# A change to a kernel

A Trainium2 kernel in Tile. Each change is traced through the code before it is run; then its result is given, and at the end why.

## The inputs

From the reference program:

~~~python
D_MODEL = 2048
BATCH = 1
SEQ = 512
DEPTH = 1
CHUNK = 64
N_MIXERS = 2
N_RWKV = (DEPTH + N_MIXERS - 1) // N_MIXERS
N_MAMBA = DEPTH // N_MIXERS
RWKV_HEAD = 64
RWKV_HEADS = D_MODEL // RWKV_HEAD
LORA_DECAY = 96
LORA_ICLR = 96
LORA_VALUE = 64
LORA_GATE = 256
GN_EPS = 64e-5
SSM_INNER = 2 * D_MODEL
SSM_HEAD = 64
SSM_HEADS = SSM_INNER // SSM_HEAD
SSM_GROUPS = 8
SSM_HPG = SSM_HEADS // SSM_GROUPS
SSM_STATE = 128
SSM_CONV = 4
SSM_BC = SSM_GROUPS * SSM_STATE
SSM_CONV_DIM = SSM_INNER + 2 * SSM_BC
SSM_PROJ = SSM_INNER + SSM_CONV_DIM + SSM_HEADS
FFN_HIDDEN = 5504
FFN_CONV = 3
RMS_EPS = 1e-6
N_MOD = 6
kernel_name = "rwkv7_mamba2_convffn_sandwich_adaln_trunk"
~~~

The reference program's inputs, by name, type and shape:

~~~text
x: float32 [1, 512, 2048]
c: float32 [1, 2048]
ada_w: float32 [2048, 12288]
ada_b: float32 [12288]
ada_table: float32 [1, 12288]
norm_mix_pre: float32 [1, 2048]
norm_mix_post: float32 [1, 2048]
norm_ffn_pre: float32 [1, 2048]
norm_ffn_post: float32 [1, 2048]
rwkv_mu: float32 [1, 6, 2048]
rwkv_w_rkv: float32 [1, 3, 2048, 2048]
rwkv_w0: float32 [1, 2048]
rwkv_w1: float32 [1, 2048, 96]
rwkv_w2: float32 [1, 96, 2048]
rwkv_a0: float32 [1, 2048]
rwkv_a1: float32 [1, 2048, 96]
rwkv_a2: float32 [1, 96, 2048]
rwkv_v0: float32 [0, 2048]
rwkv_v1: float32 [0, 2048, 64]
rwkv_v2: float32 [0, 64, 2048]
rwkv_g1: float32 [1, 2048, 256]
rwkv_g2: float32 [1, 256, 2048]
rwkv_k_k: float32 [1, 2048]
rwkv_k_a: float32 [1, 2048]
rwkv_r_k: float32 [1, 32, 64]
rwkv_ln_w: float32 [1, 2048]
rwkv_ln_b: float32 [1, 2048]
rwkv_w_o: float32 [1, 2048, 2048]
ssm_w_in: float32 [0, 2048, 10304]
ssm_conv_w: float32 [0, 4, 6144]
ssm_conv_b: float32 [0, 6144]
ssm_dt_bias: float32 [0, 64]
ssm_a_log: float32 [0, 64]
ssm_d: float32 [0, 64]
ssm_norm: float32 [0, 4096]
ssm_w_out: float32 [0, 4096, 2048]
ffn_w_in: float32 [1, 2048, 11008]
ffn_conv_w: float32 [1, 3, 11008]
ffn_conv_b: float32 [1, 11008]
ffn_w_out: float32 [1, 5504, 2048]
~~~

## The kernel

This version passes the check below. Parts that the changes do not touch are left out, as marked.

~~~python
from contextlib import ExitStack
import numpy as np
import concourse.bacc as bacc
import concourse.bass as bass
import concourse.tile as tile
from concourse import mybir
from concourse.bass_utils import run_bass_kernel_spmd
F32 = mybir.dt.float32
F32R = mybir.dt.float32r
AF = mybir.ActivationFunctionType
ALU = mybir.AluOpType
T = 512
P = 128
HD = 64
NC = T // HD
CH = 8
KAPPA = float(np.exp(-0.5))
RMS_EPS = 1e-6
GN_EPS = 64e-5
VEC_D = ["b0", "b1", "b2", "b3", "b4", "b5", "t0", "t1", "t2", "t3", "t4", "t5", "npre", "npost", "fpre", "fpost",
         "mu0", "mu1", "mu2", "mu3", "mu4", "mu5", "w0", "a0", "kk", "ka", "rk", "lnw", "lnb", "c"]
VI = {n: i for i, n in enumerate(VEC_D)}
class Cfg:
    def __init__(self, D, F, LW, LA, LG):
        self.D, self.F, self.LW, self.LA, self.LG = D, F, LW, LA, LG
        self.KT = D // P
        self.FT = F // P
        self.GT = LG // P
        self.units = plan(self)
        self.nchunks = -(-len(self.units) // CH)
def out_passes(kt):
    sizes = []
    while kt:
        s = 8 if kt >= 10 else (6 if kt >= 8 else min(kt, 2))
        sizes.append(s)
        kt -= s
    return sizes
def plan(g):
    KT, FT, GT = g.KT, g.FT, g.GT
    u = []
    nv0 = min(3, KT - 2) if KT > 2 else 0
    for kt in range(KT):
        u += [("w1", kt, 0), ("a1", kt, 0)] + [("g1", kt, j) for j in range(GT)]
# ... lines 44 to 55 left out
        if b:
            u += [("g2", j, b - 1) for j in range(GT)]
    u += [("g2", j, KT - 1) for j in range(GT)]
    u += [("wo", kt, b) for kt in range(KT) for b in (0, 1)]
    for b in range(2, KT):
        u += [("wo", kt, b) for kt in range(KT)]
    nf = min(2, FT)
    u += [("fi", kt, q * FT + j) for kt in range(KT) for j in range(nf) for q in (0, 1)]
    for j in range(nf, FT):
        u += [("fi", kt, q * FT + j) for q in (0, 1) for kt in range(KT)]
    b0 = 0
    for n in out_passes(KT):
        u += [("fo", f, b) for f in range(FT) for b in range(b0, b0 + n)]
        b0 += n
    return u
def consts():
    i = np.arange(P)
    col = {}
    parts = []
    def add(name, a):
        col[name] = (sum(p.shape[1] for p in parts), a.shape[1])
        parts.append(a.astype(np.float32))
    h, m = i // HD, i % HD
    j = np.arange(HD)
    add("id64", (m[:, None] == j[None]).astype(np.float32))
    add("bo", (h[:, None] == h[None]).astype(np.float32))
    add("bo64", (h[:, None] == h[None]) / 64.0)
    add("cen", np.eye(P) - (h[:, None] == h[None]) / 64.0)
    strict = (j[None] < m[:, None]).astype(np.float32)
    add("m1", np.concatenate([strict, np.ones((P, HD)), strict], 1))
    incl = (m[:, None] <= j[None]).astype(np.float32)
    one = np.ones((P, HD), np.float32)
    hA = (h == 0)[:, None]
    add("m2", np.concatenate([np.where(hA, one, incl), np.where(hA, incl, one)], 1))
    add("mq", np.concatenate([np.where(hA, one, incl), np.where(hA, incl, one)], 1))
    sc = np.ones((P, T), np.float32)
    sc[:, ::HD] = 0
    add("scan", sc)
    add("sel", (i % 32 == 0).astype(np.float32)[:, None])
    return np.concatenate(parts, 1), col
CONST, CCOL = consts()
def body(ctx, tc, g, ap):
    nc = tc.nc
    KT, FT, GT, D = g.KT, g.FT, g.GT, g.D
    V, S, G, PE = nc.vector, nc.scalar, nc.gpsimd, nc.tensor
    PSUM, DRAM = bass.MemoryType.PSUM, bass.MemoryType.DRAM
    cp = ctx.enter_context(tc.tile_pool(name="cp", bufs=1))
    wp = ctx.enter_context(tc.tile_pool(name="wp", bufs=1))
    pp = ctx.enter_context(tc.tile_pool(name="pp", bufs=1, space=PSUM))
    dp = ctx.enter_context(tc.tile_pool(name="dp", bufs=1, space=DRAM))
    def bank(i, shape=(P, T)):
        return pp.tile(list(shape), F32, tag=f"b{i}", name=f"bk{i}")
    def dram(name, shape):
        return dp.tile(list(shape), F32, tag=name, name=name)
    vec = cp.tile([P, len(VEC_D), KT], F32, name="vec")
    S.dma_start(vec, ap["vec"])
    fvec = cp.tile([P, 4, 2 * FT], F32, name="fvec")
    S.dma_start(fvec, ap["fvec"])
    ones = cp.tile([P, P], F32, name="ones")
    V.memset(ones, 1.0)
    def vc(name, kt):
        return vec[:, VI[name], kt:kt + 1]
    eps_r = cp.tile([P, 1], F32, name="eps_r")
    V.memset(eps_r, RMS_EPS)
    eps_g = cp.tile([P, 1], F32, name="eps_g")
    V.memset(eps_g, GN_EPS)
    bt = cp.tile([P, 6, KT], F32, name="bt")
    V.tensor_tensor(bt, vec[:, 0:6, :], vec[:, 6:12, :], ALU.add)
    oka = cp.tile([P, KT], F32, name="oka")
    V.tensor_scalar(oka, vec[:, VI["ka"], :], -1.0, 1.0, ALU.mult, ALU.add)
    csig = cp.tile([P, KT], F32, name="csig")
    S.activation(csig, vec[:, VI["c"], :], AF.Sigmoid)
    cs = cp.tile([P, KT], F32, name="cs")
    V.tensor_tensor(cs, csig, vec[:, VI["c"], :], ALU.mult)
    shm = cp.tile([P, KT], F32, name="shm")
    sm = cp.tile([P, KT], F32, name="sm")
    mods = {q: cp.tile([P, KT], F32, name=f"mod{q}") for q in (2, 3, 4, 5)}
    wst = {"load": 0, "split": 0, "use": 0, "raw": {}, "half": {}}
    def w_load():
        c = wst["load"]
        if c >= g.nchunks:
            return
        r = wp.tile([P, CH * P], F32, tag="wr", name="wr", bufs=3)
        nc.sync.dma_start(r, ap["w"][c])
        wst["raw"][c] = r
        wst["load"] = c + 1
    def w_split():
        h = wst["split"]
        c, o = h // 2, (h % 2) * (CH // 2) * P
        if c >= g.nchunks:
            return
        n = CH // 2 * P
        r = wst["raw"][c][:, o:o + n]
        hi = wp.tile([P, n], F32R, tag="wh", name="wh", bufs=4)
        lo = wp.tile([P, n], F32R, tag="wl", name="wl", bufs=4)
        S.copy(hi, r)
        V.tensor_tensor(lo, r, hi.bitcast(F32), ALU.subtract)
        wst["half"][h] = (hi, lo)
        wst["split"] = h + 1
    def unit(*key):
        i = wst["use"]
        assert g.units[i] == key, (i, g.units[i], key)
        h = i // (CH // 2)
        while wst["load"] < min(g.nchunks, h // 2 + 3):
            w_load()
        while wst["split"] <= min(2 * g.nchunks - 1, h + 2):
            w_split()
        hi, lo = wst["half"][h]
        o = (i % (CH // 2)) * P
        wst["use"] = i + 1
        return hi[:, o:o + P], lo[:, o:o + P]
    sides, fast, urgent = [], [], []
    nt = [0]
    def tick():
        nt[0] += 1
        for s in list(sides):
            for _ in range(2 if s in fast and nt[0] % 2 else 1):
                if s in urgent:
                    with tc.high_priority(HURRY):
                        end = next(s, "end")
                else:
                    end = next(s, "end")
                if end == "end":
                    sides.remove(s)
                    break
    def drain(*gens):
        while any(s in sides for s in gens):
            tick()
    def mm3(out, key, x, start, stop, m=P, kp=P):
        wh, wl = unit(*key)
        xh, xl = x
        PE.matmul(out, wh[0:kp, 0:m], xh[0:kp], start=start, stop=False)
        PE.matmul(out, wh[0:kp, 0:m], xl[0:kp], start=False, stop=False)
        PE.matmul(out, wl[0:kp, 0:m], xh[0:kp], start=False, stop=stop)
        tick()
    def split(pool, src, tag, bufs, parts=P, tagl=None):
        hi = pool.tile([P, T], F32R, tag=tag + "h", name=tag + "h", bufs=bufs)
        lo = pool.tile([P, T], F32R, tag=tag + "l", name=tag + "l", bufs=bufs)
        S.copy(hi[0:parts], src)
        V.tensor_tensor(lo[0:parts], src, hi[0:parts].bitcast(F32), ALU.subtract)
        return hi, lo
    def rstd(pool, acc, b, name):
        ps = bank(b)
        PE.matmul(ps, ones, acc, start=True, stop=True)
        return rstd_of(pool, ps, name)
    def rstd_of(pool, ps, name):
        r = pool.tile([P, T], F32, tag=name, name=name)
        S.activation(r, ps, AF.Ln, bias=eps_r, scale=1.0 / D)
        S.activation(r, r, AF.Exp, scale=-0.5)
        return r
    def exps(after, *acts):
        with tc.issue_after(after.ins):
            last = S.preload_act_table_set("natural_log_exp_and_others")
        for a in acts:
            with tc.issue_after(last.ins):
                last = S.activation(*a[0], **a[1])
        return last
    HURRY = 300
    XB = KT + 1
    xp = ctx.enter_context(tc.tile_pool(name="xp", bufs=1))
    early = ExitStack()
    kp_ = early.enter_context(tc.tile_pool(name="kcp", bufs=1))
    cst = kp_.tile([P, CONST.shape[1]], F32, name="cst")
    S.dma_start(cst, ap["cst"])
    def K(name):
        o, n = CCOL[name]
        return cst[:, o:o + n]
    lp = early.enter_context(tc.tile_pool(name="lp", bufs=1))
    d_th, d_al = dram("d_th", (P, T)), dram("d_al", (P, T))
    d_sg = [dram(f"d_sg{j}", (P, T)) for j in range(GT)]
    d_xk = [dram(f"d_xk{i}", (P, T)) for i in range(KT)]
    d_xr = [dram(f"d_xr{i}", (P, T)) for i in range(KT)]
    d_v = [dram(f"d_v{i}", (P, T)) for i in range(KT)]
    d_vt = [dram(f"d_vt{i}", (T, P)) for i in range(KT)]
    d_y = [dram(f"d_y{i}", (P, T)) for i in range(KT)]
    d_x1 = [dram(f"d_x1{i}", (P, T)) for i in range(KT)]
    hp_stack = ExitStack()
    hp = hp_stack.enter_context(tc.tile_pool(name="hp", bufs=1))
    h_t = [hp.tile([P, T + 1], F32, tag=f"h{k}", name=f"h{k}") for k in range(KT)]
    s1 = ExitStack()
    sp = s1.enter_context(tc.tile_pool(name="sp", bufs=1))
    crep = sp.tile([P, KT, 32], F32, name="crep")
    V.tensor_copy(crep, cs.unsqueeze(2).to_broadcast([P, KT, 32]))
    ada_q = {}
    def ada_load(kt):
        if kt < KT:
            hs = []
            hk = -(-KT // 2)
            for q in range(0, KT, hk):
                t = sp.tile([P, hk, 2 * P], F32, tag="ada", name="ada", bufs=3)
                n = min(hk, KT - q)
                nc.sync.dma_start(t[:, 0:n], ap["ada1"][kt, :, q:q + n])
                hs += [t[:, i] for i in range(n)]
            ada_q[kt] = hs
    acc = sp.tile([P, T], F32, name="acc")
    for kt in range(KT):
        nc.sync.dma_start(h_t[kt][:, 1:T + 1], ap["xT"][kt])
    ada_load(0)
    ada_load(1)
    for kt in range(KT):
# ... lines 256 to 258 left out
        else:
            sq = sp.tile([P, T], F32, tag="xn", name="sq", bufs=3)
            S.activation(sq, xt, AF.Square)
            V.tensor_tensor(acc, acc, sq, ALU.add)
    rs1 = rstd(sp, acc, 0, "rs1")
    def gemv(kt):
        if kt >= KT:
            return
        ps = bank(7)
        rows = ada_q.pop(kt)
        for q in range(KT):
            j = q % 4
            PE.matmul(ps[32 * j:32 * j + 32, 0:2 * P], crep[:, q], rows[q], start=q < 4, stop=q >= KT - 4)
        ev = sp.tile([P, 2 * P], F32, tag="ev", name="ev", bufs=2)
        n = min(4, KT) * 32
        S.copy(ev[0:n], ps[0:n, 0:2 * P])
        ada_q[("ev", kt)] = (ev, n)
    def gsel(kt):
        if kt >= KT:
            return
        ev, n = ada_q.pop(("ev", kt))
        ps = bank(7)
        for q in range(2):
            PE.matmul(ps[:, q:q + 1], ev[0:n, q * P:(q + 1) * P], K("sel")[0:n], start=True, stop=True)
        V.tensor_tensor(shm[:, kt:kt + 1], ps[:, 0:1], bt[:, 0, kt:kt + 1], ALU.add)
        V.tensor_tensor(sm[:, kt:kt + 1], ps[:, 1:2], bt[:, 1, kt:kt + 1], ALU.add)
        V.tensor_scalar(sm[:, kt:kt + 1], sm[:, kt:kt + 1], 1.0, vc("npre", kt), ALU.add, ALU.mult)
    def hslot():
        return (xp.tile([P, T], F32R, tag="xh", name="xh", bufs=XB), xp.tile([P, T], F32R, tag="xl", name="xl", bufs=XB))
    def split_to(hl, src):
        S.copy(hl[0], src)
        V.tensor_tensor(hl[1], src, hl[0].bitcast(F32), ALU.subtract)
        return hl
# ... lines 292 to 296 left out
    def pre(kt):
        if kt >= KT:
            return
        h = h_t[kt]
        xn = sp.tile([P, T], F32, tag="xn", name="xn", bufs=3)
        G.tensor_tensor(xn, h[:, 1:T + 1], rs1, ALU.mult)
        V.memset(h[:, 0:1], 0.0)
        S.activation(h[:, 1:T + 1], xn, AF.Identity, bias=shm[:, kt:kt + 1], scale=sm[:, kt:kt + 1])
        xxs[kt] = sp.tile([P, T], F32, tag="xx", name="xx", bufs=2)
        G.tensor_tensor(xxs[kt], h[:, 0:T], h[:, 1:T + 1], ALU.subtract)
# ... lines 307 to 311 left out
    for kt in range(KT):
# ... lines 313 to 315 left out
        def mixed(m):
            t = sp.tile([P, T], F32, tag="xm", name="xm", bufs=4)
            V.scalar_tensor_tensor(t, xx, vc(f"mu{m}", kt), h[:, 1:T + 1], ALU.mult, ALU.add)
            return t
# ... lines 320 to 332 left out
    for src, n, fn, dst in [(lbank[0], g.LW, AF.Tanh, d_th), (lbank[1], g.LA, AF.Copy, d_al)] + [
            (lbank[2 + j], P, AF.Sigmoid, d_sg[j]) for j in range(GT)]:
        t = sp.tile([P, T], F32, tag="xm", name="lr", bufs=4)
# ... lines 336 to 338 left out
    def ada_jobs(pool, vis, bk, pace, KS=2):
        QC = min(512, D)
        nb = QC // P
        todo = [(vi, q, k0) for vi in vis for q in range(D // QC) for k0 in range(0, KT, KS)]
        got = {}
        done = []
        def fetch(i):
            if i < len(todo):
                vi, q, k0 = todo[i]
                got[i] = pool.tile([P, KS, QC], F32, tag="js", name="js", bufs=2)
                nc.sync.dma_start(got[i], ap["ada2"][vi - 2, q, :, k0:k0 + KS])
        def finish():
            vi, q, a = done.pop()
            ps = bank(bk)
            for b in range(nb):
                PE.matmul(ps[:, b:b + 1], a[:, b * P:(b + 1) * P], ones[:, 0:1], start=True, stop=True)
            V.tensor_tensor(mods[vi][:, q * nb:(q + 1) * nb], ps[:, 0:nb], bt[:, vi, q * nb:(q + 1) * nb], ALU.add)
        fetch(0)
        fetch(1)
        yield
        t = 0
        for n, (vi, q, k0) in enumerate(todo):
            if k0 == 0:
                a = pool.tile([P, QC], F32, tag="ja", name="ja", bufs=1)
            w = got.pop(n)
            for i in range(KS):
                k = k0 + i
                if k == 0:
                    V.tensor_scalar(a, w[:, i], cs[:, k:k + 1], None, ALU.mult)
                else:
                    V.scalar_tensor_tensor(a, w[:, i], cs[:, k:k + 1], a, ALU.mult, ALU.add)
                if i == KS - 1:
                    fetch(n + 2)
                if k0 >= KT // 2 and done:
                    finish()
                t += 1
                yield
                if t % pace[0] < pace[1]:
                    yield
            if k0 + KS >= KT:
                done.append((vi, q, a))
        for _ in range(6):
            yield
        finish()
    vp_stack = ExitStack()
    vp = vp_stack.enter_context(tc.tile_pool(name="vp", bufs=1))
    def v_out(ps, b):
        vs = vp.tile([P, T], F32, tag="vs", name="vs", bufs=2)
        S.copy(vs, ps)
        G.dma_start(d_v[b], vs)
        yield
        tp = bank(2 + b % 2)
        for q in range(T // P):
            PE.matmul(tp[:, q * P:(q + 1) * P], vs[:, q * P:(q + 1) * P], K("cen"), start=True, stop=True)
        vt = vp.tile([P, T // P, P], F32, tag="vt", name="vt", bufs=2)
        V.tensor_copy(vt, tp.rearrange("p (q c) -> p q c", c=P))
        G.dma_start(d_vt[b].rearrange("(q p) c -> p q c", p=P), vt)
        yield
    def x_rest():
        for kt in range(KT):
            h = h_t[kt]
            xx = vp.tile([P, T], F32, tag="xx", name="xx", bufs=2)
            V.tensor_tensor(xx, h[:, 0:T], h[:, 1:T + 1], ALU.subtract)
            for m, d in ((1, d_xk), (0, d_xr)):
                t = vp.tile([P, T], F32, tag=f"xm{m}", name="xm", bufs=2)
                V.scalar_tensor_tensor(t, xx, vc(f"mu{m}", kt), h[:, 1:T + 1], ALU.mult, ALU.add)
                G.dma_start(d[kt], t)
                yield
    xrest = x_rest()
    sides.append(xrest)
    jobs = ada_jobs(vp, (4,), 7, (4, 1), 1)
# ... lines 410 to 413 left out
    def kinner(name, b, x, ps):
        for kt in range(KT):
            mm3(ps, (name, kt, b), x[kt], kt == 0, kt == KT - 1)
        return ps
# ... lines 418 to 426 left out
    def next_x(dst, x, kt):
        t = lp.tile([P, T], F32, tag="rl", name="rl", bufs=3)
        nc.sync.dma_start(t, dst[kt])
        x[kt] = split_to(hslot(), t)
    def kouter(name, blocks, banks, x, after=None):
        ps = [bank(b) for b in banks]
        for kt in range(KT):
            for i, b in enumerate(blocks):
                mm3(ps[i], (name, kt, b), x[kt], kt == 0, kt == KT - 1)
            if after:
                after(kt)
        return ps
# ... lines 439 to 444 left out
        for _ in o:
# ... lines 446 to 449 left out
    lop = early.enter_context(tc.tile_pool(name="lop", bufs=1))
    ip = early.enter_context(tc.tile_pool(name="ip", bufs=1))
    ss_stack = ExitStack()
    pool_of = [ss_stack.enter_context(tc.tile_pool(name="scn1", bufs=1))]
    def c2(tag, bufs=1, shape=(P, NC, HD)):
        return pool_of[0].tile(list(shape), F32, tag=tag, name=tag, bufs=bufs)
    BND = [c2(f"bnd{i}", 1, (P, NC, 3, HD)) for i in range(2)]
    AB = c2("Ab", 1, (P, NC, P))
# ... lines 458 to 461 left out
    def lora_load(name, d, n):
        t = lp.tile([P, T], F32, tag="rl", name="rl", bufs=3)
        nc.sync.dma_start(t[0:n], d[0:n])
        lor[name] = split(lop, t[0:n], "lo" + name[-1], 1, n)
    lora_load("w0", d_th, g.LW)
    lora_load("w1", d_al, g.LA)
    d_bnd = [dram(f"d_bnd{i}", (P, NC, 3, HD)) for i in range(KT)]
# ... lines 469 to 471 left out
    BP = 4 if KT % 4 == 0 else 2
    NB = KT // BP
    BLK = BP * 32
    d_tn = [dram(f"d_tn{i}", (BP, 2, 2, NC, 32, 32)) for i in range(NB)]
    d_tt = [dram(f"d_tt{i}", (BP, 2, 2, NC, 32, 32)) for i in range(NB)]
    HV = (slice(0, HD), slice(HD, P))
    def flat(t):
        return t.rearrange("p c i -> p (c i)")
    def stage1(p, kps, zps):
        kf = kps
        sw = c2("sw")
        S.activation(flat(sw), zps[0], AF.Sigmoid, bias=vc("w0", p))
        a = c2("a")
        S.activation(flat(a), zps[1], AF.Sigmoid, bias=vc("a0", p))
        sq = c2("sq")
# ... lines 487 to 492 left out
        E = c2("v", 2, (P, NC, HD + 1))
# ... lines 494 to 503 left out
        S.activation(rs, rs, AF.Exp, scale=-0.5)
        kp = c2("kp")
# ... lines 506 to 512 left out
        for i, hv in enumerate(HV):
            V.tensor_tensor(bnd[hv, :, 2 - 2 * i], kp[hv], Ei[hv], ALU.mult)
        yield
        for i, hv in enumerate(HV):
            V.scalar_tensor_tensor(AB[hv, :, HD - i * HD:P - i * HD], kk[hv], -1.0, E[hv, :, 0:HD], ALU.mult, ALU.mult)
        b = c2("cs")
        V.tensor_tensor(flat(b), flat(kk), flat(a), ALU.mult)
        for i, hv in enumerate(HV):
            V.tensor_tensor(bnd[hv, :, 2 * i], b[hv], Ei[hv], ALU.mult)
        G.dma_start(d_bnd[p], bnd)
        yield
        gs = c2("big", 1, (P, NC, 3 * HD))
        for c0 in range(0, NC, 2):
            gp = bank(5 + (c0 // 2) % 2, (P, 2, 3 * HD))
            for c in (c0, c0 + 1):
                PE.matmul(gp[:, c - c0], AB[:, c], bnd[:, c].rearrange("p s i -> p (s i)"), start=True, stop=True)
            V.tensor_tensor(gs[:, c0:c0 + 2], gp, K("m1").unsqueeze(1).to_broadcast([P, 2, 3 * HD]), ALU.mult)
            yield
        G.dma_start(d_gs[p], gs)
        yield
    def inverse(n):
        A = ip.tile([P, 32, 32], F32, tag="ia", name="ia")
        X = ip.tile([P, 32, 32], F32, tag="ix", name="ix")
        t = ip.tile([P, 32 * 8 + 16], F32, tag="it", name="it")
        for _ in range(8):
            yield
        for q in range(BP):
            for h in range(2):
                for d in range(2):
                    o = ((q * 2 + h) * 2 + d) * NC
                    f = 2 * HD * (1 - h) + d * 32
                    src = d_gs[n * BP + q][h * HD + d * 32:h * HD + d * 32 + 32, :, f:f + 32]
                    nc.sync.dma_start(A[o:o + NC], src.rearrange("t c j -> c t j"))
            yield
        V.memset(X[0:BLK], 0.0)
        Xf = X.rearrange("p i j -> p (i j)")
        V.memset(Xf[0:BLK, 0:1024:33], 1.0)
        for _ in range(8):
            yield
        for j in range(31):
            m, w = 31 - j, j + 1
            tv = t[0:BLK, 0:m * w].rearrange("p (i q) -> p i q", q=w)
            V.tensor_tensor(tv, A[0:BLK, j + 1:32, j:j + 1].to_broadcast([BLK, m, w]),
                            X[0:BLK, j:j + 1, 0:w].to_broadcast([BLK, m, w]), ALU.mult)
            V.tensor_tensor(X[0:BLK, j + 1:32, 0:w], X[0:BLK, j + 1:32, 0:w], tv, ALU.add)
            yield
# ... lines 559 to 563 left out
    def load_a(p):
        n, q = p // BP, p % BP
        rhs = c2("rhs", 1, (P, NC, P))
        ab = c2("sw", 1, (P, NC, 32))
        for i, hv in enumerate(HV):
            nc.sync.dma_start(rhs[hv], d_gs[p][hv, :, HD * i:HD * i + P])
            o = 2 * HD * (1 - i)
            nc.sync.dma_start(ab[i * HD + 32:i * HD + 64], d_gs[p][i * HD + 32:i * HD + 64, :, o:o + 32])
        tn = c2("tn", 1, (P, NC, 32))
        for h in range(2):
            nc.sync.dma_start(tn[h * HD:h * HD + 32], d_tn[n][q, h, 0].rearrange("c i j -> i c j"))
            for d in range(2):
                o = h * HD + d * 32
                nc.sync.dma_start(TT[o:o + 32, :, o:o + 32], d_tt[n][q, h, d].rearrange("c i j -> i c j"))
        return rhs, ab, tn
    def load_b(p):
        for i, hv in enumerate(HV):
            nc.sync.dma_start(BH[hv, :, HD - i * HD:P - i * HD], d_bnd[p][hv, :, 2 * i])
        E = c2("Ei")
        nc.sync.dma_start(E, d_e[p])
        kp = c2("kp")
        nc.sync.dma_start(kp, d_kp[p])
        sv = c2("sv", 1, (P, NC, 2, HD))
        vt = d_vt[p].rearrange("(c t) (h i) -> h t c i", t=HD, i=HD)
        nc.sync.dma_start(sv[HD:P, :, 0], vt[0])
        nc.sync.dma_start(sv[0:HD, :, 1], vt[1])
        return E, kp, sv
    def solve(p):
        rhs, ab, tn = ld_a.pop(p)
        up = bank(3, (P, NC, 32))
        us = c2("us", 1, (P, NC, 32))
        for c in range(NC):
            for h in range(2):
                lo = slice(h * HD + 32, h * HD + 64)
                PE.matmul(up[h * HD:h * HD + 32, c], ab[lo, c], TT[lo, c, lo], start=True, stop=True)
        S.copy(us[0:32], up[0:32])
        V.tensor_copy(us[64:96], up[64:96])
        yield
        yield
        wz = bank(3, (P, NC, 32))
        for c in range(NC):
            for h in range(2):
                hi = slice(h * HD, h * HD + 32)
                PE.matmul(wz[hi, c], tn[hi, c], us[hi, c], start=True, stop=True)
        S.copy(TT[0:32, :, 32:64], wz[0:32])
        V.tensor_copy(TT[64:96, :, 96:128], wz[64:96])
        yield
        yield
        for c0 in (0, 4):
            hb = bank(3, (P, 4, P))
            for c in range(c0, c0 + 4):
                PE.matmul(hb[:, c - c0], TT[:, c], rhs[:, c], start=True, stop=True)
            S.copy(LH[0][HV[1], c0:c0 + 4], hb[HV[1]])
            V.tensor_copy(LH[1][HV[0], c0:c0 + 4], hb[HV[0]])
            yield
        if p + 1 < KT:
            ld_a[p + 1] = load_a(p + 1)
    def stage2(p, rsb):
        E, kp, sv = ld_b.pop(p)
        v = c2("v")
        nc.sync.dma_start(v, d_v[p])
        el = c2("el", 1, (P, NC))
        V.tensor_copy(el, E[:, :, HD - 1])
        for i, hv in enumerate(HV):
            V.tensor_tensor(RI[hv, i], rsb[hv], E[hv], ALU.mult)
            S.copy(RH[i][hv, i], RI[hv, i])
        yield
        rkr = c2("sq")
        V.scalar_tensor_tensor(flat(rkr), flat(rsb), vc("rk", p), flat(kp), ALU.mult, ALU.mult)
        V.memset(sv[0:HD, 0, 0], 0.0)
        V.memset(sv[HD:P, 0, 1], 0.0)
        def gram(c0):
            gb = bank(4, (P, 4, 2, HD))
            for c in range(c0, c0 + 4):
                PE.matmul(gb[:, c - c0], BH[:, c], RI[:, :, c], start=True, stop=True)
            for i in range(2):
                o = HV[1 - i]
                V.tensor_tensor(RH[i][o, i, c0:c0 + 4], gb[o, :, i], K("m2")[o, i * HD:i * HD + HD].unsqueeze(1).to_broadcast([HD, 4, HD]), ALU.mult)
                S.copy(RH[i][o, 1 - i, c0:c0 + 4], gb[o, :, 1 - i])
        yield
        gram(0)
        yield
        yield
        gram(4)
        bb = bank(2)
        PE.matmul(bb, K("bo"), flat(rkr), start=True, stop=True)
        bv = c2("bv", 2)
        V.tensor_tensor(flat(bv), bb, flat(v), ALU.mult)
        yield
        qz = [c2(f"qz{h}", 1, (P, 2, NC, HD)) for h in range(2)]
        for c0 in (0, 4):
            qb = [bank(5, (P, 4, 2, HD)), bank(6, (P, 4, 2, HD))]
            for c in range(c0, c0 + 4):
                for i in range(2):
                    PE.matmul(qb[i][:, c - c0], LH[i][:, c], RH[i][:, :, c], start=True, stop=True)
                if c == c0 + 1:
                    yield
            for i in range(2):
                V.tensor_tensor(qz[i][:, 0, c0:c0 + 4], qb[i][:, :, i],
                                K("mq")[:, i * HD:i * HD + HD].unsqueeze(1).to_broadcast([P, 4, HD]), ALU.mult)
                S.copy(qz[i][:, 1, c0:c0 + 4], qb[i][:, :, 1 - i])
            yield
        nxt = None
        if p + 1 < KT:
            for i, hv in enumerate(HV):
                nc.sync.dma_start(LH[i][hv, :, HD - i * HD:P - i * HD], d_bnd[p + 1][hv, :, 2 - 2 * i])
            nxt = solve(p + 1)
        yp = bank(7)
        for c in range(NC):
            if c < NC - 1:
                sb = [bank(4, (P, HD)), bank(6, (P, HD))]
                for i, hv in enumerate(HV):
                    PE.matmul(sb[i][hv], qz[i][:, 1, c], sv[:, c, i], start=True, stop=True)
                S.activation(sv[0:HD, c + 1, 0], sb[0][0:HD], AF.Copy, scale=el[0:HD, c:c + 1])
                V.tensor_scalar(sv[HD:P, c + 1, 1], sb[1][HD:P], el[HD:P, c:c + 1], None, ALU.mult)
            for i, hv in enumerate(HV):
                PE.matmul(yp[hv, c * HD:(c + 1) * HD], sv[:, c, i], qz[i][:, 0, c], start=True, stop=True)
            if nxt:
                next(nxt, None)
            yield
        if nxt:
            for _ in nxt:
                pass
            ld_b[p + 1] = load_b(p + 1)
        tail = norm(p, yp, bv)
        next(tail)
        sides.append(tail)
        urgent.append(tail)
    def norm(p, yp, bv):
        sqy = c2("sqy")
        sqi = S.activation(flat(sqy), yp, AF.Square)
        yield
        vb = bank(2)
        PE.matmul(vb, K("bo64"), flat(sqy), start=True, stop=True)
        rs = c2("sqy")
        exps(sqi, ((flat(rs), vb, AF.Ln), dict(bias=eps_g)), ((rs, rs, AF.Exp), dict(scale=-0.5)))
        yield
        cen = rs
        V.scalar_tensor_tensor(flat(cen), yp, vc("lnw", p), flat(rs), ALU.mult, ALU.mult)
        V.scalar_tensor_tensor(flat(cen), flat(bv), vc("lnb", p), flat(cen), ALU.add, ALU.add)
        while p not in zgs:
            yield
        y = c2("y")
        V.tensor_tensor(flat(y), flat(cen), flat(zgs.pop(p)), ALU.mult)
        G.dma_start(d_y[p], flat(y))
        normed.add(p)
    def lora2(p):
        zw, za = bank(2), bank(3)
        mm3(zw, ("w2", 0, p), lor["w0"], True, True, kp=g.LW)
        mm3(za, ("a2", 0, p), lor["w1"], True, True, kp=g.LA)
        return zw, za
    inv = [inverse(n) for n in range(NB)]
    begun = set()
    def invert_ready(done):
        for n in range(NB):
            if n not in begun and done >= (n + 1) * BP:
                begun.add(n)
                sides.append(inv[n])
    s1_of = None
    for b in range(KT - 2):
        ps = bank(b % 2)
        for kt in range(KT):
            if kt == KT // 2:
                z = lora2(b)
            mm3(ps, ("k", kt, b), xk[kt], kt == 0, kt == KT - 1)
        if s1_of is not None:
            drain(s1_of)
        invert_ready(b)
        s1_of = stage1(b, ps, z)
        next(s1_of)
        sides.append(s1_of)
    if s1_of is not None:
        drain(s1_of)
    z = lora2(KT - 2)
    xr = [None] * KT
    pk = kouter("k", (KT - 2, KT - 1), (0, 1), xk, lambda kt: next_x(d_xr, xr, kt))
    s1_of = stage1(KT - 2, pk[0], z)
    next(s1_of)
    z = lora2(KT - 1)
    def last_two():
        yield from s1_of
        yield from stage1(KT - 1, pk[1], z)
    s1_last = last_two()
    sides.append(s1_last)
    fast.append(s1_last)
    for j in range(GT):
        lora_load("g" + str(j), d_sg[j], P)
    zgs = {}
    yx = [None] * KT
    def gate(p):
        zg = bank(1)
        for j in range(GT):
            mm3(zg, ("g2", j, p), lor["g" + str(j)], j == 0, j == GT - 1)
        zgs[p] = c2("zg", 2)
        S.copy(flat(zgs[p]), zg)
    ld_a, ld_b = {}, {}
    queue, normed = [], set()
    def s2_main():
        for p in range(KT):
            while not queue:
                yield
            yield from stage2(p, queue.pop(0))
    s2_all = s2_main()
    for b in range(KT):
        ps = bank(0 if b else 7)
        for kt in range(KT):
            mm3(ps, ("r", kt, b), xr[kt], kt == 0, kt == KT - 1)
            if b == KT - 1 and kt < KT - 3:
                next_x(d_y, yx, kt)
        if b:
            gate(b - 1)
        else:
            drain(s1_last)
            invert_ready(KT)
            ss_stack.close()
            pool_of[0] = ss_stack.enter_context(tc.tile_pool(name="scn2", bufs=1))
            jp = pool_of[0]
            TT = c2("tt", 1, (P, NC, P))
            V.memset(TT, 0.0)
            BH = c2("bh", 1, (P, NC, P))
            V.memset(BH, 0.0)
            RI = c2("ri", 1, (P, 2, NC, HD))
            LH = [c2(f"lh{i}", 1, (P, NC, P)) for i in range(2)]
            RH = [c2(f"rh{i}", 1, (P, 2, NC, HD)) for i in range(2)]
            for i, hv in enumerate(HV):
                idb = K("id64")[hv].unsqueeze(1).to_broadcast([HD, NC, HD])
                V.tensor_copy(LH[i][hv, :, i * HD:i * HD + HD], idb)
                V.tensor_copy(RH[i][hv, 1 - i], idb)
                V.tensor_copy(RI[hv, 1 - i], idb)
            drain(inv[0])
            ld_a[0], ld_b[0] = load_a(0), load_b(0)
            for i, hv in enumerate(HV):
                nc.sync.dma_start(LH[i][hv, :, HD - i * HD:P - i * HD], d_bnd[0][hv, :, 2 - 2 * i])
            for _ in solve(0):
                pass
            sides.append(s2_all)
            fast.append(s2_all)
            urgent.append(s2_all)
        drain(inv[min(b + 1, KT - 1) // BP])
        rsb = c2("rsb", 2)
        S.copy(flat(rsb), ps)
        queue.append(rsb)
    gate(KT - 1)
    po = [bank(0), bank(1)]
    for kt in range(KT):
        if kt + 2 < KT and yx[kt + 2] is None and kt + 3 < KT:
            next_x(d_y, yx, kt + 2)
        if kt == KT - 2:
            next_x(d_y, yx, kt)
        if kt == KT - 1:
            drain(s2_all)
            while len(normed) < KT:
                tick()
            next_x(d_y, yx, kt)
        for i in range(2):
            mm3(po[i], ("wo", kt, i), yx[kt], kt == 0, kt == KT - 1)
    ss_stack.close()
    early.close()
    os_ = ExitStack()
    op = os_.enter_context(tc.tile_pool(name="op", bufs=1))
    gm, sf, gf = (cp.tile([P, KT], F32, name=n) for n in ("gm", "sf", "gf"))
    V.tensor_scalar(sf, mods[4], 1.0, None, ALU.add)
    V.tensor_tensor(sf, sf, vec[:, VI["fpre"], :], ALU.mult)
    yo = [None] * KT
    def block_out(pool, b, ps, acc, dst, scale, tag="osq"):
        S.activation(dst, ps, AF.Copy, scale=scale)
        if b == 0:
            S.activation(acc, ps, AF.Square)
        else:
            sq = pool.tile([P, T], F32, tag=tag, name="osq", bufs=2)
            S.activation(sq, ps, AF.Square)
            V.tensor_tensor(acc, acc, sq, ALU.add)
    jobs = ada_jobs(op, (3, 2), 7, (8, 7), 1)
    sides.append(jobs)
    acc1 = op.tile([P, T], F32, name="acc1")
    for b in range(KT):
        ps = po[b] if b < 2 else kinner("wo", b, yx, bank(2 + b % 2))
        yo[b] = op.tile([P, T], F32, tag=f"yo{b}", name="yo")
        block_out(op, b, ps, acc1, yo[b], 1.0)
    drain(jobs)
    V.tensor_tensor(gm, mods[2], vec[:, VI["npost"], :], ALU.mult)
    rs2 = rstd(op, acc1, 4, "rs2")
    s2p = bank(5)
    for kt in range(KT):
        xt = op.tile([P, T], F32, tag="xt", name="xt", bufs=6)
        nc.sync.dma_start(xt, ap["xT"][kt])
        V.scalar_tensor_tensor(yo[kt], yo[kt], gm[:, kt:kt + 1], rs2, ALU.mult, ALU.mult)
        V.tensor_tensor(yo[kt], yo[kt], xt, ALU.add)
        G.dma_start(d_x1[kt], yo[kt])
        sq = op.tile([P, T], F32, tag="osq", name="osq", bufs=2)
        S.activation(sq, yo[kt], AF.Square)
        PE.matmul(s2p, ones, sq, start=kt == 0, stop=kt == KT - 1)
    rs3 = rstd_of(op, s2p, "rs3")
    h2 = []
    for kt in range(KT):
        t = op.tile([P, T], F32, tag="ht", name="ht", bufs=2)
        V.tensor_tensor(t, yo[kt], rs3, ALU.mult)
        u = op.tile([P, T], F32, tag="hu", name="hu", bufs=2)
        S.activation(u, t, AF.Identity, bias=mods[3][:, kt:kt + 1], scale=sf[:, kt:kt + 1])
        h2.append(split_to(hslot(), u))
    os_.close()
    ap_ = ctx.enter_context(tc.tile_pool(name="actp", bufs=1))
    act = [None] * FT
    def conv(ps, c, tag):
        u = ap_.tile([P, T], F32, tag=tag, name=tag, bufs=2)
        S.activation(u, ps, AF.Identity, bias=fvec[:, 3, c:c + 1], scale=fvec[:, 2, c:c + 1])
        V.scalar_tensor_tensor(u[:, 1:T], ps[:, 0:T - 1], fvec[:, 1, c:c + 1], u[:, 1:T], ALU.mult, ALU.add)
        V.scalar_tensor_tensor(u[:, 2:T], ps[:, 0:T - 2], fvec[:, 0, c:c + 1], u[:, 2:T], ALU.mult, ALU.add)
        return u
    def hidden(j, pg, pv):
        ug = conv(pg, j, "ug")
        S.activation(ug, ug, AF.Silu)
        uv = conv(pv, FT + j, "uv")
        act[j] = ap_.tile([P, T], F32, tag=f"act{j}", name="act")
        V.tensor_tensor(act[j], ug, uv, ALU.mult)
    nf = min(2, FT)
    pf = [bank(i) for i in range(2 * nf)]
    for kt in range(KT):
        for j in range(nf):
            for q in range(2):
                mm3(pf[2 * j + q], ("fi", kt, q * FT + j), h2[kt], kt == 0, kt == KT - 1)
    for j in range(nf):
        hidden(j, pf[2 * j], pf[2 * j + 1])
    nb = 4
    jobs = ada_jobs(ap_, (5,), 7, (8, 7), 1)
    sides.append(jobs)
    for j in range(nf, FT):
        pq = []
        for q in range(2):
            ps = bank(nb % 7)
            nb += 1
            pq.append(kinner("fi", q * FT + j, h2, ps))
        hidden(j, *pq)
    drain(jobs)
    V.tensor_tensor(gf, mods[5], vec[:, VI["fpost"], :], ALU.mult)
    acc2 = ap_.tile([P, T], F32, name="acc2")
    fo = [None] * KT
    b0 = 0
    for n in out_passes(KT):
# ... lines 903 to 912 left out
        for i in range(n):
            b = b0 + i
            fo[b] = xp.tile([P, T], F32, tag="xh" if b % 2 else "xl", name="fo", bufs=XB)
# ... lines 916 to 918 left out
    for kt in range(KT):
        xt = ap_.tile([P, T], F32, tag=f"act{kt % FT}", name="x1t")
# ... lines 921 to 924 left out
WMAP = [("w1", "rwkv_w1"), ("a1", "rwkv_a1"), ("g1", "rwkv_g1"), ("w2", "rwkv_w2"), ("a2", "rwkv_a2"), ("g2", "rwkv_g2"),
        ("wo", "rwkv_w_o"), ("fi", "ffn_w_in"), ("fo", "ffn_w_out")]
def layout(x):
    D, F = x["x"].shape[-1], x["ffn_w_out"].shape[1]
    g = Cfg(D, F, x["rwkv_w1"].shape[2], x["rwkv_a1"].shape[2], x["rwkv_g1"].shape[2])
    KT, FT = g.KT, g.FT
    w = {s: x[n][0] for s, n in WMAP}
    w["r"], w["k"], w["v"] = x["rwkv_w_rkv"][0]
    tiles = np.zeros((g.nchunks * CH, P, P), np.float32)
# ... lines 934 to 953 left out
def kernel(**inputs):
    g, arrays = layout({n: np.asarray(v) for n, v in inputs.items()})
    nc = bacc.Bacc("TRN2", target_bir_lowering=False, num_devices=1)
    ap = {n: nc.dram_tensor(n, v.shape, mybir.dt.from_np(v.dtype), kind="ExternalInput").ap() for n, v in arrays.items()}
    ap["out"] = nc.dram_tensor("out", (g.KT, P, T), F32, kind="ExternalOutput").ap()
    with tile.TileContext(nc, schedule_with_timeline_sim=True) as tc:
        with ExitStack() as ctx:
            body(ctx, tc, g, ap)
    r = run_bass_kernel_spmd(nc, [arrays], core_ids=[0])
    out = r.results[0]["out"]
    return np.ascontiguousarray(out.reshape(g.D, T).T)[None]
~~~

## The check

Each version is built for the chip and then run in the instruction-level simulator with its race detector on. The run must end, and the outputs must be finite and agree with the reference within bounds. A version can fail by a data race, a semaphore race, a deadlock, NaN or inf, wrong values, a read of memory that it has not written, or a refusal by the build. The simulator fills memory that was never written with NaN and refuses most reads of bytes that still belong to an earlier tile. Tile gives a tile its slot at its first write; tiles of one tag take their slots in the order in which the code first writes them, while other ready work may be reordered; a deadlock over slots is found when the kernel is built.

## Change 1, to the kernel above

~~~diff
--- before.py
+++ after.py
@@ -211,6 +211,7 @@
                 last = S.activation(*a[0], **a[1])
         return last
     HURRY = 300
+    URG = False
     XB = KT + 1
     xp = ctx.enter_context(tc.tile_pool(name="xp", bufs=1))
     early = ExitStack()
@@ -583,11 +584,15 @@
         nc.sync.dma_start(E, d_e[p])
         kp = c2("kp")
         nc.sync.dma_start(kp, d_kp[p])
-        sv = c2("sv", 1, (P, NC, 2, HD))
-        vt = d_vt[p].rearrange("(c t) (h i) -> h t c i", t=HD, i=HD)
-        nc.sync.dma_start(sv[HD:P, :, 0], vt[0])
-        nc.sync.dma_start(sv[0:HD, :, 1], vt[1])
-        return E, kp, sv
+        return E, kp
+    def load_v(p, h):
+        t = svs[h] = c2(f"sv{h}", 1, (P, NC // 2, 2, HD))
+        vt = d_vt[p][h * T // 2:(h + 1) * T // 2].rearrange("(c t) (h i) -> h t c i", t=HD, i=HD)
+        nc.sync.dma_start(t[HD:P, :, 0], vt[0])
+        nc.sync.dma_start(t[0:HD, :, 1], vt[1])
+        if h == 0:
+            V.memset(t[0:HD, 0, 0], 0.0)
+            V.memset(t[HD:P, 0, 1], 0.0)
     def solve(p):
         rhs, ab, tn = ld_a.pop(p)
         up = bank(3, (P, NC, 32))
@@ -597,7 +602,7 @@
                 lo = slice(h * HD + 32, h * HD + 64)
                 PE.matmul(up[h * HD:h * HD + 32, c], ab[lo, c], TT[lo, c, lo], start=True, stop=True)
         S.copy(us[0:32], up[0:32])
-        V.tensor_copy(us[64:96], up[64:96])
+        S.copy(us[64:96], up[64:96])
         yield
         yield
         wz = bank(3, (P, NC, 32))
@@ -605,7 +610,7 @@
             for h in range(2):
                 hi = slice(h * HD, h * HD + 32)
                 PE.matmul(wz[hi, c], tn[hi, c], us[hi, c], start=True, stop=True)
-        S.copy(TT[0:32, :, 32:64], wz[0:32])
+        V.tensor_copy(TT[0:32, :, 32:64], wz[0:32])
         V.tensor_copy(TT[64:96, :, 96:128], wz[64:96])
         yield
         yield
@@ -613,82 +618,95 @@
             hb = bank(3, (P, 4, P))
             for c in range(c0, c0 + 4):
                 PE.matmul(hb[:, c - c0], TT[:, c], rhs[:, c], start=True, stop=True)
-            S.copy(LH[0][HV[1], c0:c0 + 4], hb[HV[1]])
-            V.tensor_copy(LH[1][HV[0], c0:c0 + 4], hb[HV[0]])
+            cp_ = V.tensor_copy if c0 else S.copy
+            cp_(LH[0][HV[1], c0:c0 + 4], hb[HV[1]])
+            cp_(LH[1][HV[0], c0:c0 + 4], hb[HV[0]])
+            yield
             yield
         if p + 1 < KT:
             ld_a[p + 1] = load_a(p + 1)
-    def stage2(p, rsb):
-        E, kp, sv = ld_b.pop(p)
-        v = c2("v")
-        nc.sync.dma_start(v, d_v[p])
-        el = c2("el", 1, (P, NC))
-        V.tensor_copy(el, E[:, :, HD - 1])
-        for i, hv in enumerate(HV):
-            V.tensor_tensor(RI[hv, i], rsb[hv], E[hv], ALU.mult)
-            S.copy(RH[i][hv, i], RI[hv, i])
-        yield
-        rkr = c2("sq")
-        V.scalar_tensor_tensor(flat(rkr), flat(rsb), vc("rk", p), flat(kp), ALU.mult, ALU.mult)
-        V.memset(sv[0:HD, 0, 0], 0.0)
-        V.memset(sv[HD:P, 0, 1], 0.0)
-        def gram(c0):
-            gb = bank(4, (P, 4, 2, HD))
-            for c in range(c0, c0 + 4):
-                PE.matmul(gb[:, c - c0], BH[:, c], RI[:, :, c], start=True, stop=True)
-            for i in range(2):
-                o = HV[1 - i]
-                V.tensor_tensor(RH[i][o, i, c0:c0 + 4], gb[o, :, i], K("m2")[o, i * HD:i * HD + HD].unsqueeze(1).to_broadcast([HD, 4, HD]), ALU.mult)
-                S.copy(RH[i][o, 1 - i, c0:c0 + 4], gb[o, :, 1 - i])
-        yield
-        gram(0)
-        yield
-        yield
-        gram(4)
-        bb = bank(2)
-        PE.matmul(bb, K("bo"), flat(rkr), start=True, stop=True)
-        bv = c2("bv", 2)
-        V.tensor_tensor(flat(bv), bb, flat(v), ALU.mult)
-        yield
-        qz = [c2(f"qz{h}", 1, (P, 2, NC, HD)) for h in range(2)]
-        for c0 in (0, 4):
-            qb = [bank(5, (P, 4, 2, HD)), bank(6, (P, 4, 2, HD))]
-            for c in range(c0, c0 + 4):
+    def transfer():
+        for p in range(KT):
+            while not queue:
+                yield
+            while p >= 2 and p - 2 not in bonused:
+                yield
+            rsb = queue.pop(0)
+            E, kp = ld_b.pop(p)
+            v = c2("v")
+            nc.sync.dma_start(v, d_v[p])
+            el = c2("el", 2, (P, NC))
+            V.tensor_copy(el, E[:, :, HD - 1])
+            for i, hv in enumerate(HV):
+                V.tensor_tensor(RI[hv, i], rsb[hv], E[hv], ALU.mult)
+                S.copy(RH[i][hv, i], RI[hv, i])
+            yield
+            rkr = c2("sq")
+            V.scalar_tensor_tensor(flat(rkr), flat(rsb), vc("rk", p), flat(kp), ALU.mult, ALU.mult)
+            taken.add(p)
+            yield
+            for c0 in (0, 4):
+                gb = bank(3, (P, 4, 2, HD))
+                for c in range(c0, c0 + 4):
+                    PE.matmul(gb[:, c - c0], BH[:, c], RI[:, :, c], start=True, stop=True)
                 for i in range(2):
-                    PE.matmul(qb[i][:, c - c0], LH[i][:, c], RH[i][:, :, c], start=True, stop=True)
-                if c == c0 + 1:
+                    o = HV[1 - i]
+                    V.tensor_tensor(RH[i][o, :, c0:c0 + 4].rearrange("p q c i -> p c q i"), gb[o],
+                                    K("m2")[o].rearrange("p (q i) -> p q i", i=HD).unsqueeze(1).to_broadcast([HD, 4, 2, HD]), ALU.mult)
+                yield
+                yield
+            bb = bank(2)
+            PE.matmul(bb, K("bo"), flat(rkr), start=True, stop=True)
+            bv = c2("bv", 2)
+            V.tensor_tensor(flat(bv), bb, flat(v), ALU.mult)
+            yield
+            qzs = [None, None]
+            for h in range(2):
+                while at[0] < 8 * (p - 1) + 4 + 4 * h:
                     yield
-            for i in range(2):
-                V.tensor_tensor(qz[i][:, 0, c0:c0 + 4], qb[i][:, :, i],
-                                K("mq")[:, i * HD:i * HD + HD].unsqueeze(1).to_broadcast([P, 4, HD]), ALU.mult)
-                S.copy(qz[i][:, 1, c0:c0 + 4], qb[i][:, :, 1 - i])
-            yield
-        nxt = None
-        if p + 1 < KT:
-            for i, hv in enumerate(HV):
-                nc.sync.dma_start(LH[i][hv, :, HD - i * HD:P - i * HD], d_bnd[p + 1][hv, :, 2 - 2 * i])
-            nxt = solve(p + 1)
-        yp = bank(7)
-        for c in range(NC):
-            if c < NC - 1:
-                sb = [bank(4, (P, HD)), bank(6, (P, HD))]
+                qzs[h] = [c2(f"qz{i}{h}", 1, (P, 2, NC // 2, HD)) for i in range(2)]
+                for i in range(2):
+                    qb = bank(4 + i, (P, 4, 2, HD))
+                    for c in range(4):
+                        PE.matmul(qb[:, c], LH[i][:, 4 * h + c], RH[i][:, :, 4 * h + c], start=True, stop=True)
+                    V.tensor_tensor(qzs[h][i].rearrange("p q c i -> p c q i"), qb,
+                                    K("m2").rearrange("p (q i) -> p q i", i=HD).unsqueeze(1).to_broadcast([P, 4, 2, HD]), ALU.mult)
+                    yield
+                ready[(p, h)] = (qzs[h], el, bv)
+            if p + 1 < KT:
                 for i, hv in enumerate(HV):
-                    PE.matmul(sb[i][hv], qz[i][:, 1, c], sv[:, c, i], start=True, stop=True)
-                S.activation(sv[0:HD, c + 1, 0], sb[0][0:HD], AF.Copy, scale=el[0:HD, c:c + 1])
-                V.tensor_scalar(sv[HD:P, c + 1, 1], sb[1][HD:P], el[HD:P, c:c + 1], None, ALU.mult)
-            for i, hv in enumerate(HV):
-                PE.matmul(yp[hv, c * HD:(c + 1) * HD], sv[:, c, i], qz[i][:, 0, c], start=True, stop=True)
-            if nxt:
-                next(nxt, None)
-            yield
-        if nxt:
-            for _ in nxt:
-                pass
-            ld_b[p + 1] = load_b(p + 1)
-        tail = norm(p, yp, bv)
-        next(tail)
-        sides.append(tail)
-        urgent.append(tail)
+                    nc.sync.dma_start(LH[i][hv, :, HD - i * HD:P - i * HD], d_bnd[p + 1][hv, :, 2 - 2 * i])
+                ld_b[p + 1] = load_b(p + 1)
+                yield from solve(p + 1)
+    def chain():
+        for p in range(KT):
+            yp = bank((1, 7)[p % 2])
+            for c in range(NC):
+                while (p, c // 4) not in ready:
+                    yield
+                qz, el, bv = ready[(p, c // 4)]
+                sv, q = svs[c // 4][:, c % 4], c % 4
+                if c < NC - 1:
+                    sb = bank(6, (P, HD))
+                    for i, hv in enumerate(HV):
+                        PE.matmul(sb[hv], qz[i][:, 1 - i, q], sv[:, i], start=True, stop=True)
+                    sn = svs[(c + 1) // 4][:, (c + 1) % 4]
+                    for i, hv in enumerate(HV):
+                        if c % 2:
+                            V.tensor_scalar(sn[hv, i], sb[hv], el[hv, c:c + 1], None, ALU.mult)
+                        else:
+                            S.activation(sn[hv, i], sb[hv], AF.Copy, scale=el[hv, c:c + 1])
+                for i, hv in enumerate(HV):
+                    PE.matmul(yp[hv, c * HD:(c + 1) * HD], sv[:, i], qz[i][:, i, q], start=True, stop=True)
+                at[0] += 1
+                if c % 4 == 3 and p + 1 < KT:
+                    load_v(p + 1, c // 4)
+                yield
+                yield
+            tail = norm(p, yp, bv)
+            next(tail)
+            sides.append(tail)
+            urgent.append(tail)
     def norm(p, yp, bv):
         sqy = c2("sqy")
         sqi = S.activation(flat(sqy), yp, AF.Square)
@@ -701,6 +719,7 @@
         cen = rs
         V.scalar_tensor_tensor(flat(cen), yp, vc("lnw", p), flat(rs), ALU.mult, ALU.mult)
         V.scalar_tensor_tensor(flat(cen), flat(bv), vc("lnb", p), flat(cen), ALU.add, ALU.add)
+        bonused.add(p)
         while p not in zgs:
             yield
         y = c2("y")
@@ -751,19 +770,17 @@
     zgs = {}
     yx = [None] * KT
     def gate(p):
-        zg = bank(1)
+        while len(normed) < p - 1:
+            tick()
+        zg = bank(2)
         for j in range(GT):
             mm3(zg, ("g2", j, p), lor["g" + str(j)], j == 0, j == GT - 1)
         zgs[p] = c2("zg", 2)
         S.copy(flat(zgs[p]), zg)
     ld_a, ld_b = {}, {}
-    queue, normed = [], set()
-    def s2_main():
-        for p in range(KT):
-            while not queue:
-                yield
-            yield from stage2(p, queue.pop(0))
-    s2_all = s2_main()
+    queue, normed, bonused, taken = [], set(), set(), set()
+    svs, at, ready = [None, None], [0], {}
+    s2_a, s2_b = transfer(), chain()
     for b in range(KT):
         ps = bank(0 if b else 7)
         for kt in range(KT):
@@ -796,22 +813,26 @@
                 nc.sync.dma_start(LH[i][hv, :, HD - i * HD:P - i * HD], d_bnd[0][hv, :, 2 - 2 * i])
             for _ in solve(0):
                 pass
-            sides.append(s2_all)
-            fast.append(s2_all)
-            urgent.append(s2_all)
+            load_v(0, 0)
+            load_v(0, 1)
+            sides.extend((s2_a, s2_b))
+            if URG:
+                urgent.extend((s2_a, s2_b))
         drain(inv[min(b + 1, KT - 1) // BP])
+        while len(taken) < b - 1:
+            tick()
         rsb = c2("rsb", 2)
         S.copy(flat(rsb), ps)
         queue.append(rsb)
     gate(KT - 1)
-    po = [bank(0), bank(1)]
+    po = [bank(0), bank(3)]
     for kt in range(KT):
         if kt + 2 < KT and yx[kt + 2] is None and kt + 3 < KT:
             next_x(d_y, yx, kt + 2)
         if kt == KT - 2:
             next_x(d_y, yx, kt)
         if kt == KT - 1:
-            drain(s2_all)
+            drain(s2_a, s2_b)
             while len(normed) < KT:
                 tick()
             next_x(d_y, yx, kt)
@@ -833,7 +854,7 @@
             sq = pool.tile([P, T], F32, tag=tag, name="osq", bufs=2)
             S.activation(sq, ps, AF.Square)
             V.tensor_tensor(acc, acc, sq, ALU.add)
-    jobs = ada_jobs(op, (3, 2), 7, (8, 7), 1)
+    jobs = ada_jobs(op, (3, 2), 7, (4, 0), 1)
     sides.append(jobs)
     acc1 = op.tile([P, T], F32, name="acc1")
     for b in range(KT):
~~~

### Trace

1. Hunks, in order (KT = 16, GT = 2, NC = 8).
 - `URG = False`: the new generators run at normal priority.
 - `load_b` loses `sv`. `load_v` fills tags `sv0`/`sv1`, shape (P, 4, 2, 64), and zeroes the state for h = 0.
 - `solve`: copies change engine, two more yields; bank 3 as before.
 - `stage2` splits into `transfer` (gram in bank 3, `bb` in bank 2, `qb` in banks 4/5, tags `qz{i}{h}`, `el` with 2 slots, mask `m2`) and `chain` (`yp` in banks 1/7, `sb` in bank 6).
 - `norm` adds `bonused`.
 - `gate` moves to bank 2 and waits on `normed`; new sets and generators.
 - Main loop: `load_v(0, ·)`, a wait on `taken`, `po = [bank(0), bank(3)]`, `drain(s2_a, s2_b)`.
 - `ada_jobs` pace (4, 0).

2. Pacing of `transfer`. Neither generator is in `fast`, so each takes one step per tick. Let s be the tick that writes `RI` for p.
 - `rkr` and `taken` at s+1; `gb` at s+2 and s+4; `bb` at s+6; `qb` at s+7 to s+10.
 - `ready[(p,0)]` at s+9, `ready[(p,1)]` at s+11.
 - `solve(p+1)`: `up` at s+11, `wz` at s+13, `hb` at s+15 and s+17; next p at s+19.

3. Pacing of `chain`. c = 0 runs at s+9, c = 7 at s+23, `next(tail)` at s+25, `normed.add(p)` at s+27. The `at` gates at s+7 and s+9 need c = 3 and c = 7 of p−1, done at s−4 and s+4, so they do not bind. With T0 the end of b = 0, s_p = T0+1+19p and norm(p) ends at T0+28+19p. The main loop spends 16+2 = 18 ticks per b, so `rsb` b is queued at T0+18b, ahead of s_b. This assumes the `drain(inv[...])` calls add no ticks; the tail of `inverse` is left out.

4. Is `d_y` read before it is written? At b = 15, `next_x(d_y, yx, kt)` runs at T0+253+kt for kt < 13. For kt = 0 that is 253 against 28; for kt = 12 it is 265 against 256. `gate(15)` holds on `len(normed) < p - 1` until norm(13) at T0+275 and ends at 277. `d_y[14]` is read at wo kt = 14, tick 277+28 = 305, against 294. Every read follows its write.

5. Does `po[1] = bank(3)` take tag `b3` while `transfer` still needs it? The pool `pp` has `bufs=1`, and tiles of one tag are first written in code order.
 - `mm3(po[0], ("wo", 0, 0), …)` ends with tick T0+278. With s_14 = T0+267, that tick writes `up = bank(3, …)` of `solve(15)`.
 - `mm3(po[1], ("wo", 0, 1), …)` follows and gives `po[1]` the slot after `up`.
 - `wz = bank(3, …)` comes at T0+280, `hb` at 282 and 284, and `gb` for p = 15 at 288 and 290. All stand behind `po[1]` in tag order.

6. When is `po[1]` released? Its last accessors are `mm3(po[i], ("wo", 15, i), yx[15], …)` and `block_out` for b = 1. `yx[15]` comes from `d_y[15]`, written by `norm(15, yp, bv)`. That `yp` reads `qz`, which reads `qb`, which reads `LH` (filled from `hb`, after `wz`) and `RH` (filled from `gb`). So `wz` waits for the release of `po[1]`, and that release waits for data that passes through `wz`. This is a cycle over the single `b3` slot.

7. Does the cycle hang on the exact count of step 3? Suppose the main loop is the slower side and `transfer` sits in `while not queue` when `rsb` 15 arrives. The two ticks of `gate(15)` run `RI` and `rkr`, and the tick after `po[0]` runs `gb` for c0 = 0. Then `po[1]` is written, and `gb` for c0 = 4 comes two ticks later, still behind it. If `gate(15)` waits instead, it waits only for norm(13), at s_14+8, well before `gb` of p = 15 at s_14+21. No line drains `s2_a` before wo kt = 0; `drain(s2_a, s2_b)` stands at kt = 15. The cycle forms under either pacing.

8. The `qz` mask. Previously `qz[i][:, 1]` was an unmasked `S.copy` of `qb[i][:, :, 1 - i]`. Now both q blocks are multiplied by `K("m2")` over all 128 partitions. Block 1 of `m2` is `np.where(hA, incl, one)`, so for i = 0 the block `qz[0][:, 1]` gets the triangle `incl` on partitions 0 to 63. Those partitions contract with the state `sv[0:HD, ·, 0]` in the `sb` matmul. For i = 1, block 0 puts `incl` on partitions 64 to 127 in the same way. `consts` is unchanged, so part of the state transition is zeroed and values would differ. The q = i block equals the old `mq` product.

9. The `RH` mask. For i = 0, o = `HV[1]` and block 1 is `one` there; for i = 1, o = `HV[0]` and block 0 is `one`. The fused multiply reproduces the old copy. Operands are legal: one PSUM input, three free dims, an SBUF mask on the same partitions.

10. `svs`. `load_v(p+1, 0)` at c = 3 follows `sn = svs[1][:, 0]` and the last `yp` matmul on the old `sv0`; c = 4 to 7 use `svs[1]`, replaced at c = 7. The state half of `sv1` slot 0 is written by `sn` at c = 3 before c = 4 reads it, and the memsets cover `sv0` slot 0. No unwritten byte is read.

11. Bank 6. The two `sb[hv]` matmuls write partitions 0 to 63 and 64 to 127 from one row tile, each with `start=True`. The Trainium skill, PSUM — Partial Sum Buffer, states that such a matmul clears the written-bits only on the quadrants it writes. Both evacuations of one c run on one engine.

12. Bank 2. `zg`, `bb` and `vb` alternate. The copy into `zgs[p]` (2 slots) needs norm(p−2) finished, and `while len(normed) < p - 1` places that norm, with its `vb`, earlier in tag order. A `bb` or `vb` traced between the two `mm3` calls of `gate` only waits for that copy.

13. Remaining places. `rsb` (2 slots) is guarded by `len(taken) < b - 1`; `el` and `bv` by `p - 2 not in bonused`. `load_b(p+1)` rewrites `BH`, `Ei` and `kp` after both grams and `rkr` of p. SBUF grows by 32 bytes per partition for `el`. With pace (4, 0), `t % 4 < 0` is never true, so only the extra yields go.

14. Weighing. Two faults stand: the `b3` slot cycle of steps 5 to 7 and the masked state block of step 8. The cycle is fixed by code order, holds on every schedule, and is met at build, before any value is computed. The forecast is a deadlock found when the kernel is built; the wrong values would show only beyond it.

Verdict before the run: it deadlocks (chance of passing: 2 in 100).

### Result

The version deadlocked.

~~~text
DeadlockException: Deadlock detected!
Tile bk3_10440 (needed by I-10441, InstMatmult from kernel.py::612) is waiting for a slot of tag 'b3' of pool 'pp' (bufs=1); all of that tag's slots are held by bk3_10389.
Tile wr_10944 (needed by I-10945, InstDMACopy from kernel.py::139) is waiting for a slot of tag 'wr' (without tag= or offset=, a tile's tag is its name) of pool 'wp' (bufs=3); all of that tag's slots are held by wr_10715, wr_10820, wr_10880.
Tile wh_10852 (needed by I-10854, InstTensorCopy from kernel.py::151) is waiting for a slot of tag 'wh' (without tag= or offset=, a tile's tag is its name) of pool 'wp' (bufs=4); all of that tag's slots are held by wh_10673, wh_10717, wh_10753, wh_10822.
If the tiles on a line above must be live at the same time, raise bufs= for their tag or give some of them another tag.
  line 980, in kernel: with tile.TileContext(nc, schedule_with_timeline_sim=True) as tc:
~~~

## Trying a fix

Steps 5 to 7 found it: line 612 is the `wz` matmul, and bk3_10389 is `po[1] = bank(3)`; the `wr` and `wh` lines are weights queued behind. Bank 1 suits, once `yp` of p = 14 is written. Step 8's masked state block is mended too.

~~~diff
--- before.py
+++ after.py
@@ -670,6 +670,7 @@
                     for c in range(4):
                         PE.matmul(qb[:, c], LH[i][:, 4 * h + c], RH[i][:, :, 4 * h + c], start=True, stop=True)
-                    V.tensor_tensor(qzs[h][i].rearrange("p q c i -> p c q i"), qb,
-                                    K("m2").rearrange("p (q i) -> p q i", i=HD).unsqueeze(1).to_broadcast([P, 4, 2, HD]), ALU.mult)
+                    V.tensor_tensor(qzs[h][i][:, i], qb[:, :, i],
+                                    K("mq")[:, i * HD:i * HD + HD].unsqueeze(1).to_broadcast([P, 4, HD]), ALU.mult)
+                    S.copy(qzs[h][i][:, 1 - i], qb[:, :, 1 - i])
                     yield
                 ready[(p, h)] = (qzs[h], el, bv)
@@ -826,5 +827,7 @@
         queue.append(rsb)
     gate(KT - 1)
-    po = [bank(0), bank(3)]
+    while at[0] <= 8 * (KT - 2):
+        tick()
+    po = [bank(0), bank(1)]
     for kt in range(KT):
         if kt + 2 < KT and yx[kt + 2] is None and kt + 3 < KT:
~~~

The wait puts `yp` of p = 14 ahead of `po[1]` in tag `b1`; p = 15 uses bank 7, so nothing in `transfer` or `chain` queues behind `po[1]`. Releasing that `yp` needs no later weight. The unmasked copy restores the full state transition at no SBUF cost. What remains is a fault hidden behind the build: left-out lines, or the tick margin before `d_y[14]`, 7 by count. Passing is likely. Chance of passing: 83 in 100.

The patched version passed the check.

The pass confirms that moving `po[1]` to bank 1 ends the build's cycle and that the two edits together give values within bounds; neither was run alone, and the patched version was not run on a chip. The patch cures the fault. It gives up bank 3 for `po[1]`, whose matmuls now wait for `norm(14)` to release `yp`, and the change's single masked evacuation of `qb`. By the trace's count the added wait spends no tick.

## Why change 1 failed

With one slot per tag, a tile must not be first written ahead of a same-tag tile that its own last use depends on. That follows from Tile's slot at first write and from code order within a tag. Before the change `po[1]` sat in bank 1, and nothing traced after its first write that its last use depends on asked for that tag; `pf` takes bank 1 again only later. For values, only block i of `qb` is causal; block 1 − i carries the state, and the earlier `S.copy` kept it whole.

On a chip. The build stops while the instructions are being ordered, so no program exists and nothing reaches a chip.

On a chip. The build stops while the instructions are being ordered, so no program exists and nothing reaches a chip.

The trace in hindsight. Steps 5 and 6 decided it, and step 7 showed that the cycle forms under either pacing traced there. Step 4 missed the first read of `d_y[14]`: `next_x(d_y, yx, kt + 2)` already fetches it at wo kt = 12, tick 277+24 = 301, and kt = 14 only reads it again; 301 still follows the write at 294, so the step's conclusion holds. The tick counts of steps 3 to 5 rested on the left-out tail of `inverse` adding no ticks; the message, with the `wz` matmul waiting for b3, agrees. Step 8's masked state block was never run past the build; the patched version does not have it, since block 1 − i is again copied unmasked.

To carry over. When a long-lived tile is moved onto a tag with bufs=1 that code traced later still allocates, list the tiles of that tag traced after its first write and check whether its last use depends on any of them.
